# A change to a kernel

A Trainium2 kernel in raw Bass. Each change is traced through the code before it is run; then its result is given, and at the end why.

## The inputs

From the reference program:

~~~python
D_MODEL = 1024
BATCH = 1
SEQ = 512
DEPTH = 2
CHUNK = 64
N_MEM = 256
SB_HEADS = 8
SB_HEAD_DIM = 64
SB_WIDTH = SB_HEADS * SB_HEAD_DIM
SB_BLOCK = 128
CV_WIDTH = D_MODEL // 2
CV_KERNEL = 31
SC_WIDTH = D_MODEL // 2
SC_KERNEL = 3
N_BRANCH = 3
OFF_SB = 0
OFF_CV = OFF_SB + 3 * SB_WIDTH
OFF_SC = OFF_CV + 2 * CV_WIDTH
OFF_GATE = OFF_SC + 3 * SC_WIDTH
IN_WIDTH = OFF_GATE + N_BRANCH * D_MODEL
XA_HEADS = 4
XA_HEAD_DIM = D_MODEL // XA_HEADS
PEER_HEADS = 8
N_KEYS = 128
N_EXPERTS = N_KEYS * N_KEYS
PEER_KEY_DIM = 128
PEER_TOPK = 16
PEER_BLOCK = 128
kernel_name = "hybrid_sb_conformer_shortconv_peer_block"
_drawn_inputs = setup_inputs
def setup_inputs(seed: int = 0) -> dict:
    key = jax.random.key(seed)
    ks = jax.random.split(key, 24)
    f32 = jnp.float32
    nrm = lambda k, shape, s: jax.random.normal(k, shape, f32) * s
    gain = lambda k, shape: 1.0 + 0.01 * jax.random.normal(k, shape, f32)
    L, D = DEPTH, D_MODEL
    return {
        "x": jax.random.normal(ks[0], (BATCH, SEQ, D), f32),
        "mem": jax.random.normal(ks[1], (BATCH, N_MEM, D), f32),
        "norm_mix_g": gain(ks[2], (L, D)),
        "w_in": nrm(ks[3], (L, D, IN_WIDTH), D ** -0.5),
        "conv_dw_w": nrm(ks[4], (L, CV_KERNEL, CV_WIDTH), CV_KERNEL ** -0.5),
        "conv_dw_b": nrm(ks[5], (L, CV_WIDTH), 0.01),
        "conv_ln_g": gain(ks[6], (L, CV_WIDTH)),
        "conv_ln_b": nrm(ks[7], (L, CV_WIDTH), 0.01),
        "sc_w": nrm(ks[8], (L, SC_KERNEL, SC_WIDTH), SC_KERNEL ** -0.5),
        "w_branch": nrm(ks[9], (L, N_BRANCH, SB_WIDTH, D), SB_WIDTH ** -0.5),
        "b_gate": nrm(ks[10], (L, N_BRANCH * D), 0.01),
        "w_out": nrm(ks[11], (L, D, D), D ** -0.5),
        "norm_xa_g": gain(ks[12], (L, D)),
        "norm_mem_g": gain(ks[13], (L, D)),
        "xa_wq": nrm(ks[14], (L, D, D), D ** -0.5),
        "xa_wkv": nrm(ks[15], (L, D, 2 * D), D ** -0.5),
        "xa_wo": nrm(ks[16], (L, D, D), D ** -0.5),
        "norm_ffn_g": gain(ks[17], (L, D)),
        "peer_wq": nrm(ks[18], (L, D, PEER_HEADS * 2 * PEER_KEY_DIM), D ** -0.5),
        "peer_keys": nrm(ks[19], (L, PEER_HEADS, 2, N_KEYS, PEER_KEY_DIM), PEER_KEY_DIM ** -0.5),
        "peer_u": nrm(ks[20], (L, N_EXPERTS, D), D ** -0.5),
        "peer_v": nrm(ks[21], (L, N_EXPERTS, D), PEER_HEADS ** -0.5),
        "final_g": gain(ks[22], (D,)),
    }
def setup_inputs(seed=0):
    import zlib
    import numpy as np
    out = dict(_drawn_inputs(seed))
    spreads = {}
    factors = {'conv_ln_g': 3.082,
     'conv_ln_b': 3.306,
     'b_gate': 3.616,
     'norm_xa_g': 5.547,
     'norm_mem_g': 4.755,
     'final_g': 31.926,
     'norm_ffn_g': 3.615}
    for name, (base, spread) in spreads.items():
        noise = np.random.default_rng([zlib.crc32(name.encode()), seed]).standard_normal(out[name].shape)
        drawn = base * np.exp(spread * noise) if base else spread * noise
        out[name] = __import__('jax').numpy.asarray(drawn.astype(out[name].dtype))
    for name, factor in factors.items():
        out[name] = (out[name] * factor).astype(out[name].dtype)
    return out
~~~

## The kernel

This version passes the check below. Parts that the changes do not touch are left out, as marked.

~~~python
from contextlib import ExitStack
import concourse.bass as bass
from concourse import mybir
P = 128
T = 512
D = 1024
KC = D // P
LAYERS = 2
TB = T // P
N_MEM = 256
MB = N_MEM // P
SB_TILES = 4
SB_HEADS = 8
# ... lines 14 to 19 left out
NK = 128
TOPK = 16
# ... lines 22 to 29 left out
GT = P
DT = T - GT
DB = DT // P
FRONT = 12 + 8 + 12
# ... lines 34 to 36 left out
FIRST = FRONT // 4 + KC + BACK // 4
# ... lines 38 to 44 left out
assert LEAD % 2 == 0 and LEAD + DB * BLOCK + 3 == EARLY
# ... lines 46 to 51 left out
assert SEL_EARLY % GB == 0 and SELS % GB == 0
USES = FIRST + 4 * PAIRS // 4
G1 = FRONT // 4 + KC
FR = FRONT // 4 - 1
ROUNDED = [FR + KC - 1 + 7 + USES - FIRST] * 3 + [FR + 7 + USES - FIRST]
# ... lines 57 to 59 left out
F32 = mybir.dt.float32
F32R = mybir.dt.float32r
BF16 = mybir.dt.bfloat16
U32 = mybir.dt.uint32
ACT = mybir.ActivationFunctionType
ALU = mybir.AluOpType
AX = mybir.AxisListType
# ... lines 67 to 73 stand in the diff
assert len(ROW_START) == TOPK and all((i + 1) * (w + 1) > TOPK for f, n, w in SEGS for i in range(f, f + n))
def build_trunk(nc, xT, memT, par_d, const_d, front_d, gates_d, branch_d, back_d, keys_d, expert_d, up_rows, down_rows, outT):
    gate_d = nc.dram_tensor("gate_table", (DB * GROUPS, P, NK, 16), F32, kind="Internal").ap()
    early_d = nc.dram_tensor("early_gelu", (2 * EARLY, P, DT), F32, kind="Internal").ap()
    ctx = ExitStack()
    with ctx:
        def sem(name):
            return ctx.enter_context(nc.semaphore(name))
        top = [(nc.sbuf_base + 63) // 64 * 64]
        def region(size):
            at = top[0]
            top[0] += (size + 31) // 32 * 32
            return at
        def place(name, at, shape, dt):
            return nc.alloc_sbuf_tensor_at(name, [P] + list(shape), dt, offset=at)
        SLOT = [0, 1024, 2048, 3072]
        RING = 3 * 1024 + 1536
        RAW = region(RING * 4)
        raw = place("raw", RAW, [RING], F32)
        WHI, WLO = region(RING * 4), region(RING * 4)
        whi = place("whi", WHI, [RING], F32R)
        wlo = place("wlo", WLO, [RING], F32R)
# ... lines 96 to 98 left out
        h = place("h", region(KC * T * 4), [KC, T], F32)
        XHI, XLO = region(KC * T * 4), region(KC * T * 4)
        xhi = place("xhi", XHI, [KC, T], F32R)
        xlo = place("xlo", XLO, [KC, T], F32R)
        xtok = place("xtok", XHI, [KC, T], F32)[:, :, 0:GT]
        acc = place("acc", XLO, [KC, T], F32)[:, :, 0:GT]
        E = region(24 * T * 4)
# ... lines 106 to 111 stand in the diff
        xvT = place("xvT", E + 24576, [KC, N_MEM], F32)
        xkT = place("xkT", E + 32768, [KC, N_MEM], F32)
        xv = place("xv", E + 40960, [MB, D], F32)
        ohi = place("ohi", E, [KC, T], F32R)
        olo = place("olo", E + 16384, [KC, T], F32R)
        F = region(16 * T * 4)
        qT = place("qT", F, [SB_TILES, T], F32)
# ... lines 119 to 130 left out
        S = E + 65536 + 4096
        gbuf = place("gbuf", E, [2, NK, 16], F32)
        cand = place("cand", E + 16384, [PH, CAND], F32)
        onehot2 = place("onehot2", E + 24576, [HROWS, NK], F32)
        gtile = (place("gtile0", S, [DB * GROUPS, QUAD, 16], F32), place("gtile1", E + 12288, [DB * GROUPS, QUAD, 16], F32))
        act_e = place("act_e", E + 24576, [2, 2, DT], F32)
        accd = place("accd", S, [DB, D], F32)
        ubuf = place("ubuf", E + 32768, [GB, KC, GT], F32)
        vbuf = place("vbuf", E + 49152, [GB, KC, GT], F32)
        keys = place("keys", E, [LISTS, NK], F32)
        gidx = place("gidx", E + 65536, [SEL], U32)
        gsel = place("gsel", E + 65536 + 512, [SEL], F32)
        weighted = place("weighted", E + 65536 + 1024, [2, DT], F32)
        early_even = (weighted[:, 0, :], weighted[:, 1, :])
        def early(i, m):
            return early_even[m] if i % 2 == 0 else early_odd[m][:, :]
        picks2 = (place("picks0", S, [SEL], F32), place("picks1", S + 512, [SEL], F32))
        rank = place("rank", S + 1024, [2, SEL], U32)
        eidx = place("eidx", S + 2048, [3, SEL], F32)
        vals = place("vals", S + 3584, [TB, LISTS, TOPK], F32)
# ... lines 151 to 163 stand in the diff
        sg_first = place("sg_first", SQ + 3 * T * 4, [T], F32)
        def share(dt0, b):
            return sg_first[:, :] if dt0 and b == 0 else sg[:, b, :]
        pqT = place("pqT", SQ, [2, T], F32)
        rest = place("rest", SQ + 2 * T * 4, [TB, NK], F32)
        UP = region(SB_TILES * (T + 30) * 4 + (T + 2) * 4)
        upad = place("upad", UP, [SB_TILES, T + 30], F32)
        cpad = place("cpad", UP + SB_TILES * (T + 30) * 4, [T + 2], F32)
        mem = place("mem", UP, [KC, N_MEM], F32)
# ... lines 173 to 178 stand in the diff
        def up_bank(i, m):
            return {0: 0, 1: 2, EARLY - 1: 0}.get(i, 4) + m
        def acc_bank(tb, half):
            return 2 + 2 * tb + half
        def dot_col(e):
            return small[:, 8 + e % GB:9 + e % GB]
        def gelu_col(e):
# ... lines 186 to 191 left out
        OUT_BANK = (0, 1, 2, 4, 6, 3, 5, 0)
        def cst(name, w=P):
            k = CONSTS.index(name) * P
            return const[:, k:k + w]
# ... lines 196 to 198 left out
        loaded = [sem(f"loaded{s}") for s in range(4)]
        rounded = [sem(f"rounded{s}") for s in range(4)]
        split = [sem(f"split{s}") for s in range(4)]
        used = [sem(f"used{s}") for s in range(4)]
        x_loaded, par_loaded, const_loaded, mem_loaded, keys_loaded = (
            sem(n) for n in ("x_loaded", "par_loaded", "const_loaded", "mem_loaded", "keys_loaded"))
        consts_ready = sem("consts_ready")
        sq_ready, sq_used, std_ready, xf_ready, xhi_ready, xlo_ready = (
# ... lines 207 to 214 stand in the diff
            sem(n) for n in ("mu_done", "dev_ready", "dsq_ready", "var_done", "ln_std", "ln_scaled", "chi_ready", "clo_ready"))
        sc_copied, sc_cx, sc_y, shi_ready, slo_ready = (
            sem(n) for n in ("sc_copied", "sc_cx", "sc_y", "shi_ready", "slo_ready"))
        gate_sig, br_done, br_used, mlo_ready = (sem(n) for n in ("gate_sig", "br_done", "br_used", "mlo_ready"))
        kv_copied, xvt_done, xvt_copied, xq_copied = (sem(n) for n in ("kv_copied", "xvt_done", "xvt_copied", "xq_copied"))
        xs_done, xs_neg, xs_exp, xs_norm, xt_done, xt_copied, xo_done, xohi_ready, xolo_ready = (
            sem(n) for n in ("xs_done", "xs_neg", "xs_exp", "xs_norm", "xt_done", "xt_copied", "xo_done", "xohi_ready", "xolo_ready"))
        pq_copied, score_done, score_used, top_ready = (sem(n) for n in ("pq_copied", "score_done", "score_used", "top_ready"))
        pick_diff, pick_exp, pick_ready, selT_done, selT_ready = (
            sem(n) for n in ("pick_diff", "pick_exp", "pick_ready", "selT_done", "selT_ready"))
        hot_ready = sem("hot_ready")
        rows_ready, rows_free, g_copied = (sem(n) for n in ("rows_ready", "rows_free", "g_copied"))
        g_stored = [sem(f"g_stored{k}") for k in range(2)]
        early_ready = [sem(f"early_ready{s}") for s in range(2)]
        early_stored = [sem(f"early_stored{s}") for s in range(4)]
        w_ready, eh_ready, el_ready = (sem(n) for n in ("w_ready", "eh_ready", "el_ready"))
        gt_loaded = [sem(f"gt_loaded{k}") for k in range(2)]
        act_loaded = [sem(f"act_loaded{k}") for k in range(2)]
        xt_turned, xtok_hi, gidx_ready = sem("xt_turned"), sem("xtok_hi"), sem("gidx_ready")
        u_loaded = [sem(f"u_loaded{k}") for k in range(GB)]
        v_loaded = [sem(f"v_loaded{k}") for k in range(GB)]
        dot_done, coef_ready, axpy_done = sem("dot_done"), sem("coef_ready"), sem("axpy_done")
        down_done, acc_out, acc_out2, acc_turned, h_final = (sem(n) for n in ("down_done", "acc_out", "acc_out2", "acc_turned", "h_final"))
        out_ready, out_stored = sem("out_ready"), sem("out_stored")
        block = ctx.enter_context(nc.Block())
        NORMS = 4 * KC
        zps = ps[:, 4:7, :].rearrange("p a b -> p (a b)")
        @block.sync
        def _(sp_):
            eng = sp_
            eng.dma_start(h[:, :, :], xT).then_inc(x_loaded, 16)
            eng.dma_start(const[:, :], const_d).then_inc(const_loaded, 16)
            def feed(s, L, use, row, src, width=1024):
                at = eng.snap(row)
                n = eng.snap(L * USES + use)
                eng.wait_ge(split[s], n)
                eng.dma_start(raw[:, SLOT[s]:SLOT[s] + width], src[at]).then_inc(loaded[s], 16)
# ... lines 252 to 304 left out
        def _(pool):
            eng = nc.gpsimd
            def cut(s, L, use, width=1024):
                a, b = SLOT[s], SLOT[s] + width
# ... lines 309 to 311 left out
                eng.tensor_copy(whi[:, a:b], raw[:, a:b])
                pool.drain()
                eng.tensor_tensor(wlo[:, a:b], raw[:, a:b], whi[:, a:b].bitcast(F32), ALU.subtract).then_inc(split[s], 1)
            def low(s, L, count):
                a, b = SLOT[s], SLOT[s] + 1024
                pool.wait_ge(rounded[s], L * ROUNDED[s] + count)
                eng.tensor_tensor(wlo[:, a:b], raw[:, a:b], whi[:, a:b].bitcast(F32), ALU.subtract).then_inc(split[s], 1)
            def lows(L, n, done):
                with pool.Fori(0, n) as i:
                    for s in range(4):
                        low(s, L, i + (FR + (KC - 1 if s < 3 else 0) + done + 1))
# ... lines 323 to 328 stand in the diff
                with pool.Fori(1, KC) as i:
                    for s in range(3):
                        low(s, L, i + FR)
                    cut(3, L, i + FRONT // 4, width=1536)
                with pool.Fori(G1, G1 + 5) as i:
                    for s in range(4):
                        cut(s, L, i)
                lows(L, 4, 0)
                with pool.Fori(G1 + 9, G1 + 11) as i:
# ... lines 338 to 368 left out
        def _(act):
            A = nc.scalar.activation
# ... lines 371 to 373 left out
            def round_panel(s, L, use):
                act.wait_ge(loaded[s], (L * USES + use + 1) * 16)
                A(whi[:, SLOT[s]:SLOT[s] + 1024], raw[:, SLOT[s]:SLOT[s] + 1024], ACT.Copy).then_inc(rounded[s], 1)
            def norm(L, k, src, w, hi, final=None):
                for c in range(KC):
# ... lines 379 to 382 left out
                    A(sq[:, c % 2, 0:w], src(c), ACT.Square).then_inc(sq_ready, 1)
                act.wait_ge(sq_used, L * NORMS + (k + 1) * KC)
                A(std[:, 0:w], ps[:, 7, 0:w], ACT.Sqrt, scale=1.0 / D, bias=eps6).then_inc(std_ready, 1)
                for c in range(KC if hi is not None else 0):
                    norm_hi(L, k, w, hi, c)
            def norm_hi(L, k, w, hi, c):
                act.wait_ge(xf_ready, L * NORMS + k * KC + c + 1)
                A(hi[:, c, :], xf[:, c % 2, 0:w], ACT.Copy).then_inc(xhi_ready, 1)
# ... lines 391 to 402 left out
            with act.Fori(0, LAYERS) as L:
                act.wait_ge(par_loaded, (L + 1) * 16)
                norm(L, 0, lambda c: h[:, c, :], T, xhi, L * KC)
                for i in range(12):
                    panel(i % 4, L, i // 4)
                    A((qT, kT, vT)[i // 4][:, i % 4, :], ps[:, i % 4, :], ACT.Copy, scale=0.125 if i < 4 else 1.0).then_inc(qkv_copied, 1)
                    round_panel(i % 4, L, i // 4 + 1)
                for b in range(TB):
                    act.wait_ge(vt_done, L * TB + b + 1)
                    A(vtok[:, b, :], ps[:, 4 + b, :], ACT.Copy).then_inc(vt_copied, 1)
                def cv(ct):
# ... lines 414 to 416 left out
                    A(xf[:, ct % 2, :], ps[:, n % 4, :], ACT.Sigmoid).then_inc(cv_sig, 1)
# ... lines 418 to 420 left out
                def sc_copy(ct):
# ... lines 422 to 424 left out
                    A(sc_c[:, :], ps[:, n % 4, :], ACT.Copy).then_inc(sc_copied, 1)
                def sc_hi(ct):
                    act.wait_ge(sc_y, L * SB_TILES + ct + 1)
                    A(bhi[:, 8 + ct, :], yt[:, ct % 2, :], ACT.Copy).then_inc(shi_ready, 1)
                for hd in range(SB_HEADS):
                    n = L * SB_HEADS + hd + 1
                    act.wait_ge(z_done, n)
                    A(soft[:, :], zps[:, 0:ZCOLS], ACT.Abs)
                    act.drain()
# ... lines 434 to 439 stand in the diff
                    if hd < 4:
                        cv(hd)
                    next_panel(2 * hd + 1)
                    if hd >= 4 and hd != 5:
                        sc_copy(max(0, hd - 5))
                    if hd >= 6:
                        sc_hi(hd - 6)
                    if hd % 2:
                        act.wait_ge(y_done, n)
                        A(bhi[:, hd // 2, :], ps[:, 7, :], ACT.Copy).then_inc(yhi_ready, 1)
# ... lines 450 to 452 left out
                def gate(dt, b):
                    panel(b, L, FRONT // 4 + dt)
                    A(share(dt == 0, b), ps[:, b if dt else GATE_BANK0[b], :], ACT.Sigmoid, bias=pc("bg", b * KC + dt)).then_inc(gate_sig, 1)
                    if dt + 1 < KC:
                        round_panel(b, L, FRONT // 4 + dt + 1)
                for ct in range(SB_TILES):
# ... lines 459 to 461 left out
                    A(sq[:, ct % 2, :], conv[:, ct, :], ACT.Square).then_inc(dsq_ready, 1)
# ... lines 463 to 465 left out
                A(std[:, :], ps[:, 7, :], ACT.Sqrt, scale=1.0 / (SB_TILES * P), bias=eps5).then_inc(ln_std, 1)
                for ct in range(SB_TILES):
# ... lines 468 to 470 left out
                    A(bhi[:, 4 + ct, :], conv[:, ct, :], ACT.Copy).then_inc(chi_ready, 1)
# ... lines 472 to 481 left out
                def kv_copy(i):
                    panel(i % 4, L, base + i // 4)
                    A((xkT if i < 8 else xvT)[:, i % 8, :], ps[:, i % 8, 0:N_MEM], ACT.Copy).then_inc(kv_copied, 1)
# ... lines 485 to 493 left out
                def xq_copy(i):
                    panel(i % 4, L, base + 4 + i // 4)
                    A(xqT[:, i, :], ps[:, 2 + i % 2, :], ACT.Copy, scale=XA_DH ** -0.5).then_inc(xq_copied, 1)
                    round_panel(i % 4, L, base + 4 + i // 4 + 1)
                def xv_copy():
                    for m in range(MB):
                        act.wait_ge(xvt_done, L * MB + m + 1)
                        A(xv[:, m, :], ps[:, 4 + 2 * m:6 + 2 * m, :].rearrange("p a b -> p (a b)"), ACT.Copy).then_inc(xvt_copied, 1)
# ... lines 502 to 508 left out
                def xt_copies(hd):
                    act.wait_ge(xo_done, L * (XA_HEADS * 2) + hd * 2)
                    for m in range(MB):
                        act.wait_ge(xt_done, L * (XA_HEADS * MB) + hd * MB + m + 1)
                        A(probT[:, m, :], ps[:, 4 + m, :], ACT.Copy).then_inc(xt_copied, 1)
                def xo_copies(hd):
                    for c in range(2):
                        act.wait_ge(xo_done, L * (XA_HEADS * 2) + hd * 2 + c + 1)
                        A(ohi[:, 2 * hd + c, :], ps[:, 6 + c, :], ACT.Copy).then_inc(xohi_ready, 1)
# ... lines 518 to 540 left out
                for l in range(LISTS):
# ... lines 542 to 544 left out
                    A(pqT[:, l % 2, :], ps[:, l % 4, :], ACT.Copy).then_inc(pq_copied, 1)
                    round_panel(l % 4, L, base + 8 + l // 4 + 1)
                def early_pair(i, sels=()):
                    for m in range(2):
# ... lines 549 to 554 left out
                        A(early(i, m), ps[:, up_bank(i, m), 0:DT], ACT.Gelu).then_inc(early_ready[m], 1)
                        round_panel(n % 4, L, FIRST + n // 4 + 1)
                def pick_weights(t):
                    act.wait_ge(pick_diff, L * TB + t + 1)
                    A(picks2[t % 2][:, :], picks2[t % 2][:, :], ACT.Exp).then_inc(pick_exp, 1)
                def pick_turn(t):
                    act.wait_ge(selT_done, L * DB + t)
                    A(selT[:, :, :].rearrange("p a b -> p (a b)"), ps[:, 6, 0:3 * P], ACT.Copy).then_inc(selT_ready, 1)
                def row_copies(b, k):
# ... lines 564 to 566 left out
                    for q in range(2 * k, 2 * k + 2):
                        act.wait_ge(rows_free, (L * DB + b) * P + (4 * q + 4 + HROWS))
                        A(gbuf[:, y % 2, :, 4 * (q % 4):4 * (q % 4) + 4], ps[:, q % 4, :].rearrange("p (t n) -> p n t", t=4), ACT.Copy).then_inc(g_copied, 1)
                def shares(b, k):
                    act.wait_ge(hot_ready, L * (DB * HALVES) + b * HALVES + k + 1)
                    for t in range(8 * k, 8 * k + 8):
                        A(onehot1[:, t % HROWS, :], onehot1[:, t % HROWS, :], ACT.Copy, scale=selT[:, 2, t:t + 1]).then_inc(rows_ready, 1)
                def coef(e, j=0):
# ... lines 575 to 578 left out
                    A(coef_col(e), gelu_col(e), ACT.Copy, scale=gsel[:, bass.ds(at, 1)]).then_inc(coef_ready, 1)
                for i in range(LEAD):
                    early_pair(i)
                    if i == 1:
                        act.wait_ge(xt_turned, L * 2 + 1)
                        A(xtok, ps[:, 0:2, :].rearrange("p a (b n) -> p (a b) n", n=GT), ACT.Copy).then_inc(xtok_hi, 1)
# ... lines 585 to 617 left out
                def round_share(j, r):
                    act.wait_ge(w_ready, L * PAIRS + j * STEPS + (r + 1))
                    A(eh[:, r % 2, :, :], weighted[:, :, :], ACT.Copy).then_inc(eh_ready, 1)
# ... lines 621 to 624 left out
                def steps(j, first, last):
# ... lines 626 to 645 left out
                steps(L * 0, True, False)
                with act.Fori(1, PAIRS // STEPS - 1) as j:
                    steps(j, False, False)
                steps(L * 0 + (PAIRS // STEPS - 1), False, True)
                for half in range(2):
                    for tb in range(2):
                        act.wait_ge(down_done, L * (2 * DB - 1) + half * DB + tb + 1)
                        A(accd[:, tb, half * T:(half + 1) * T], ps[:, acc_bank(tb, half), :], ACT.Copy).then_inc(acc_out, 1)
            norm(LAYERS, 0, lambda c: h[:, c, :], T, None, LAYERS * KC)
        @block.vector
        def _(dve):
            V = nc.vector
            TT, TS, STT = V.tensor_tensor, V.tensor_scalar, V.scalar_tensor_tensor
            drain = dve.drain
            def panel(s, L, use):
                dve.wait_ge(used[s], L * USES + use + 1)
            def low(n):
                s = n % 4
# ... lines 664 to 674 stand in the diff
            def norm(L, k, src, w, g, lo, hi):
                dve.wait_ge(std_ready, L * 4 + k + 1)
                V.reciprocal(std[:, 0:w], std[:, 0:w])
                drain()
                def low(c):
                    dve.wait_ge(xhi_ready, L * NORMS + k * KC + c + 1)
                    TT(lo[:, c, :], xf[:, c % 2, 0:w], hi[:, c, :].bitcast(F32), ALU.subtract).then_inc(xlo_ready, 1)
                for c in range(KC):
                    if c >= 2:
                        drain()
                    STT(out=xf[:, c % 2, 0:w], in0=src(c), scalar=pc(g, c), in1=std[:, 0:w], op0=ALU.mult, op1=ALU.mult).then_inc(xf_ready, 1)
                    if c:
                        low(c - 1)
                low(KC - 1)
                drain()
            V.memset(small[:, 0:1], 1e-6).then_inc(consts_ready, 1)
            V.memset(small[:, 1:2], 1e-5).then_inc(consts_ready, 1)
            V.memset(cpad[:, 0:2], 0.0).then_inc(rows_free, HROWS)
            V.memset(upad[:, 0, 0:2], 0.0).then_inc(h_final, KC)
# ... lines 694 to 699 stand in the diff
            dve.nop(nofuse=True)
            with dve.Fori(0, LAYERS) as L:
                drain()
                dve.wait_ge(par_loaded, (L + 1) * 16)
                for ct in range(SB_TILES):
# ... lines 705 to 712 stand in the diff
                def taps(ct, lo, hi):
                    for k in range(lo, hi):
                        drain()
                        w = pc("cw", ct * CV_TAPS + k)
                        if k == 0:
                            ins = TS(conv[:, ct, :], upad[:, ct, 0:T], w, pc("cb", ct), ALU.mult, ALU.add)
                        else:
                            ins = STT(out=conv[:, ct, :], in0=upad[:, ct, k:k + T], scalar=w, in1=conv[:, ct, :], op0=ALU.mult, op1=ALU.add)
                    if hi == CV_TAPS:
                        ins.then_inc(conv_ready, 1)
                def sc(ct):
# ... lines 724 to 726 left out
                    TT(cpad[:, 2:2 + T], ps[:, x0 % 4, :], sc_c[:, :], ALU.mult).then_inc(sc_cx, 1)
                    drain()
                    TS(sc_o[:, :], cpad[:, 0:T], pc("scw", ct * SC_TAPS), None, ALU.mult)
                    for k in range(1, SC_TAPS):
                        drain()
                        STT(out=sc_o[:, :], in0=cpad[:, k:k + T], scalar=pc("scw", ct * SC_TAPS + k), in1=sc_o[:, :], op0=ALU.mult, op1=ALU.add)
                    drain()
                    TT(yt[:, ct % 2, :], ps[:, b0 % 4, :], sc_o[:, :], ALU.mult).then_inc(sc_y, 1)
                def sc_lo(ct):
                    dve.wait_ge(shi_ready, L * SB_TILES + ct + 1)
# ... lines 737 to 751 stand in the diff
                        drain()
                        sc(hd - 5)
                    if hd % 2:
                        dve.wait_ge(yhi_ready, L * SB_TILES + hd // 2 + 1)
                        TT(blo[:, hd // 2, :], ps[:, 7, :], bhi[:, hd // 2, :].bitcast(F32), ALU.subtract).then_inc(ylo_ready, 1)
                taps(3, 16, CV_TAPS)
# ... lines 758 to 762 left out
                for ct in range(SB_TILES):
                    STT(out=conv[:, ct, :], in0=ps[:, 6, :], scalar=-1.0 / (SB_TILES * P), in1=conv[:, ct, :],
                        op0=ALU.mult, op1=ALU.add).then_inc(dev_ready, 1)
                dve.wait_ge(ln_std, L + 1)
                V.reciprocal(std[:, :], std[:, :])
                drain()
                for ct in range(SB_TILES):
                    TT(conv[:, ct, :], conv[:, ct, :], std[:, :], ALU.mult).then_inc(ln_scaled, 1)
                for ct in range(SB_TILES):
                    dve.wait_ge(chi_ready, L * SB_TILES + ct + 1)
                    TT(blo[:, 4 + ct, :], conv[:, ct, :], bhi[:, 4 + ct, :].bitcast(F32), ALU.subtract).then_inc(clo_ready, 1)
                drain()
                def merge(dt, order, last, bank=(3, 4, 5), first=False):
                    total = share(first, 0)
                    for n, b in enumerate(order):
# ... lines 778 to 782 left out
                        TT(share(first, b), ps[:, bank[b], :], share(first, b), ALU.mult).then_inc(br_used, 1)
# ... lines 784 to 789 left out
                    TT(mglo[:, dt, :], total, mghi[:, dt, :].bitcast(F32), ALU.subtract).then_inc(mlo_ready, 1)
# ... lines 791 to 794 left out
                def residual(use, part=range(KC)):
                    for i in part:
                        panel(i % 4, L, use + i // 4)
                        TT(h[:, i, :], h[:, i, :], ps[:, i % 4, :], ALU.add).then_inc(h_ready, 1)
# ... lines 799 to 804 left out
                def softmax(hd):
# ... lines 806 to 809 left out
                    TS(small[:, a:a + 4], small[:, a + 16:a + 20], -1.0, None, ALU.mult).then_inc(xs_neg, 1)
# ... lines 811 to 813 left out
                    for tb in range(TB):
                        TS(prob[:, hd % 2, tb * N_MEM:(tb + 1) * N_MEM], prob[:, hd % 2, tb * N_MEM:(tb + 1) * N_MEM],
                           small[:, a + 24 + tb:a + 25 + tb], None, ALU.mult).then_inc(xs_norm, 1)
                for hd in range(XA_HEADS + 1):
                    if hd < XA_HEADS:
                        softmax(hd)
                    if hd:
                        for c in range(2 * hd - 2, 2 * hd):
                            dve.wait_ge(xohi_ready, L * KC + c + 1)
                            TT(olo[:, c, :], ps[:, 6 + c % 2, :], ohi[:, c, :].bitcast(F32), ALU.subtract).then_inc(xolo_ready, 1)
# ... lines 824 to 868 left out
                def pick_gaps(t):
# ... lines 870 to 872 left out
                    TT(p3, p3, small[:, 40:48].unsqueeze(2).to_broadcast([P, PH, TOPK]), ALU.subtract).then_inc(pick_diff, 1)
# ... lines 874 to 884 left out
                for l in range(LISTS):
# ... lines 886 to 892 left out
                    for tb in range(TB):
                        V.max_index(inds[:, tb, l, 1:9], vals[:, tb, l, 0:8], scores[tb]).then_inc(score_used, 1)
# ... lines 895 to 936 left out
                def onehots(b, k):
                    at = 8 * k % HROWS
                    dve.wait_ge(rows_free, (L * DB + b) * P + (8 * k + 8))
                    for q, hot in ((1, onehot2), (0, onehot1)):
                        ins = TT(hot[:, at:at + 8, :], selT[:, q, 8 * k:8 * k + 8].unsqueeze(2).to_broadcast([P, 8, NK]),
                                 cst("iota").unsqueeze(1).to_broadcast([P, 8, NK]), ALU.is_equal)
                    ins.then_inc(hot_ready, 1)
# ... lines 944 to 980 left out
                for r in range(PAIRS):
# ... lines 982 to 985 left out
                    if r == 0:
                        for m in range(2):
                            hold(early_ready[m], (L + 1) * EARLY - 1)
                        TT(by_group(weighted[:, :, :]), by_group(weighted[:, :, :]), gates, ALU.mult).then_inc(w_ready, 1)
                    elif r == 1:
                        for m in range(2):
                            dve.wait_ge(early_ready[m], (L + 1) * EARLY)
                            ins = TT(by_group(weighted[:, m:m + 1, :]), by_group(early_odd[m][:, :].unsqueeze(1)), gates[:, m:m + 1], ALU.mult)
                        ins.then_inc(w_ready, 1)
                    else:
                        dve.wait_ge(act_loaded[k], (L * (STORED // 2) + r // 2) * 16)
                        TT(by_group(weighted[:, :, :]), by_group(act_e[:, k, :, :]), gates, ALU.mult).then_inc(w_ready, 1)
# ... lines 998 to 1002 left out
                    TT(el[:, k, :, :], weighted[:, :, :], eh[:, k, :, :].bitcast(F32), ALU.subtract).then_inc(el_ready, 1)
# ... lines 1004 to 1008 left out
                for half in range(2):
# ... lines 1010 to 1013 left out
                    V.tensor_copy(accd[:, 2, half * T:(half + 1) * T], ps[:, acc_bank(2, half), :]).then_inc(acc_out2, 1)
                for c in range(KC):
                    dve.wait_ge(acc_turned, L * KC + c + 1)
                    TT(h[:, c, :], h[:, c, :], ps[:, OUT_BANK[c], :], ALU.add).then_inc(h_final, 1)
# ... lines 1018 to 1020 left out
            for c in range(KC):
                STT(out=h[:, c, :], in0=h[:, c, :], scalar=pc("fin_g", c), in1=std[:, :], op0=ALU.mult, op1=ALU.mult).then_inc(out_ready, 1)
        @block.tensor
        def _(pe):
            MM, TR = nc.tensor.matmul, nc.tensor.transpose
            def linear(s, L, use, out, ahi, alo, chunks=range(KC), w0=0, done=None, part=None, each=None, t0=0):
                part = part or range(len(chunks))
                if part[0] == 0:
                    pe.wait_ge(split[s], L * USES + use + 1)
                for i in part:
# ... lines 1031 to 1034 left out
                    for n, (w, x) in enumerate(((whi, ahi), (whi, alo), (wlo, ahi))):
                        ins = MM(out, w[:, a:a + P], x[:, c, t0:], start=(i == 0 and n == 0), stop=(i == len(chunks) - 1 and n == 2))
                if part[-1] == len(chunks) - 1:
                    ins.then_inc(used[s] if done is None else done, 1)
            def two_linears(L, use, ahi, alo, ready):
                for s in range(2):
                    pe.wait_ge(split[s], L * USES + use + 1)
                for c in range(KC):
                    pe.wait_ge(xlo_ready, ready + (c + 1))
                    for s in range(2):
                        a = SLOT[s] + c * P
                        for n, (w, x) in enumerate(((whi, ahi), (whi, alo), (wlo, ahi))):
                            ins = MM(ps[:, s, :], w[:, a:a + P], x[:, c, :], start=(c == 0 and n == 0), stop=(c == KC - 1 and n == 2), skip_group_check=True)
                        if c == KC - 1:
                            ins.then_inc(used[s], 1)
            def norm(L, k, w):
                for c in range(KC):
                    pe.wait_ge(sq_ready, L * NORMS + k * KC + c + 1)
                    MM(ps[:, 7, 0:w], cst("ones"), sq[:, c % 2, 0:w], start=(c == 0), stop=(c == KC - 1)).then_inc(sq_used, 1)
# ... lines 1054 to 1058 left out
            with pe.Fori(0, LAYERS) as L:
# ... lines 1060 to 1069 left out
                for b in range(TB):
                    for t in range(SB_TILES):
                        ins = TR(ps[:, 4 + b, t * P:(t + 1) * P], vT[:, t, b * P:(b + 1) * P], cst("ident"))
                    ins.then_inc(vt_done, 1)
                pe.wait_ge(vt_copied, (L + 1) * TB)
                def front(n, part=range(KC)):
                    if part[0]:
# ... lines 1077 to 1084 left out
                    linear(n % 4, L, 3 + n // 4, ps[:, n % 4, :], xhi, xlo, part=part)
                for hd in range(SB_HEADS):
                    r, tile = 64 * (hd % 2), hd // 2
                    pe.wait_ge(a_ready, L * SB_HEADS + hd)
                    for sb in range(TB):
                        z = zps[:, ZO[sb]:ZO[sb] + ZW[sb]]
                        MM(z, kT[r:r + 64, tile, sb * P:(sb + 1) * P], qT[r:r + 64, tile, sb * P:T], start=(sb != 3), stop=False, skip_group_check=True)
                        ins = MM(z[:, 0:P], identb[:, :], negmaskb[:, :], start=False, stop=False, skip_group_check=True)
# ... lines 1093 to 1104 stand in the diff
                    pe.wait_ge(ylo_ready, L * SB_TILES + tile)
                    for sb in range(TB):
                        ins = MM(ps[r:r + 64, 7, sb * P:T], vtok[:, sb, hd * 64:(hd + 1) * 64], soft[:, ZO[sb]:ZO[sb] + ZW[sb]],
                                 start=(sb == 0), stop=(sb == TB - 1), skip_group_check=True)
                    ins.then_inc(y_done, 1)
                for n in range(16, 20):
                    front(n)
                def branch(dt, b, bank, last=2, each=None):
                    linear(3, L, dt + FRONT // 4, ps[:, bank, :], bhi, blo, range(4 * b, 4 * b + 4), 4 * b, None if b == last else br_done, each=each)
                pe.wait_ge(sc_y, L * SB_TILES + 3)
                linear(0, L, FRONT // 4, ps[:, GATE_BANK0[0], :], xhi, xlo)
                linear(1, L, FRONT // 4, ps[:, GATE_BANK0[1], :], xhi, xlo)
                pe.wait_ge(conv_ready, (L + 1) * SB_TILES)
                for ct in range(SB_TILES):
                    ins = MM(ps[:, 6, :], cst("ones"), conv[:, ct, :], start=(ct == 0), stop=(ct == SB_TILES - 1))
                ins.then_inc(mu_done, 1)
                linear(2, L, FRONT // 4, ps[:, GATE_BANK0[2], :], xhi, xlo)
# ... lines 1122 to 1124 left out
                for ct in range(SB_TILES):
                    pe.wait_ge(dsq_ready, L * SB_TILES + ct + 1)
                    MM(ps[:, 7, :], cst("ones"), sq[:, ct % 2, :], start=(ct == 0), stop=(ct == SB_TILES - 1)).then_inc(var_done, 1)
# ... lines 1128 to 1171 left out
                def xa_scores(hd):
                    pe.wait_ge(xs_exp, (L * XA_HEADS + hd) * TB)
                    pe.wait_ge(xq_copied, L * KC + 2 * hd + 2)
                    for tb in range(TB):
                        for c in range(2):
                            ins = MM(ps[:, tb // 2, (tb % 2) * N_MEM:(tb % 2 + 1) * N_MEM],
                                     xqT[:, 2 * hd + c, tb * P:(tb + 1) * P], xkT[:, 2 * hd + c, :], start=(c == 0), stop=(c == 1))
                    ins.then_inc(xs_done, 1)
                def xa_turn(hd):
                    pe.wait_ge(xs_norm, (L * XA_HEADS + hd + 1) * TB)
                    pe.wait_ge(xt_copied, L * (XA_HEADS * MB) + hd * MB)
                    for m in range(MB):
                        for tb in range(TB):
                            a = tb * N_MEM + m * P
                            ins = TR(ps[:, 4 + m, tb * P:(tb + 1) * P], prob[:, hd % 2, a:a + P], cst("ident"))
                        ins.then_inc(xt_done, 1)
                def xa_out(hd):
                    pe.wait_ge(xt_copied, L * (XA_HEADS * MB) + (hd + 1) * MB)
                    pe.wait_ge(xolo_ready, L * KC + 2 * hd)
                    for c in range(2):
                        for m in range(MB):
                            ins = MM(ps[:, 6 + c, :], xv[:, m, (2 * hd + c) * P:(2 * hd + c + 1) * P], probT[:, m, :], start=(m == 0), stop=(m == MB - 1))
                        ins.then_inc(xo_done, 1)
# ... lines 1195 to 1198 left out
                for m in range(MB):
                    for c in range(KC):
                        ins = TR(ps[:, 4 + 2 * m + c // 4, (c % 4) * P:(c % 4 + 1) * P], xvT[:, c, m * P:(m + 1) * P], cst("ident"))
                    ins.then_inc(xvt_done, 1)
# ... lines 1203 to 1245 left out
                def score(l):
# ... lines 1247 to 1249 left out
                    for tb in range(TB):
                        ins = MM(ps[:, 4 + l % 4, tb * NK:(tb + 1) * NK], pqT[:, l % 2, tb * P:(tb + 1) * P], keys[:, l, :], start=True, stop=True)
                    ins.then_inc(score_done, 1)
# ... lines 1253 to 1258 left out
                def turn_gathered(n, x):
                    for c in range(KC):
                        ins = TR(ps[:, 2 * n + c // 4, (c % 4) * P:(c % 4 + 1) * P], x[:, c, 0:GT].bitcast(F32), cst("ident"))
                    ins.then_inc(xt_turned, 1)
# ... lines 1263 to 1266 left out
                def turn(t):
                    pe.wait_ge(pick_ready, L * DB + t)
                    for q in range(3):
                        ins = TR(ps[:, 6, q * P:(q + 1) * P], eidx[:, q, :], cst("ident"))
                    ins.then_inc(selT_done, 1)
# ... lines 1272 to 1302 left out
                def down(r, parity, use, first=False, last=False):
                    pe.wait_ge(el_ready, L * PAIRS + r + 1)
                    for m in range(2):
                        s = 2 * parity + m
                        pe.wait_ge(split[s], L * USES + use + (FIRST + PAIRS // 2 + 1))
                        for half in range(2):
                            a = SLOT[s] + half * T
                            for tb in range(DB):
                                w = slice(tb * P, (tb + 1) * P)
                                for q, (x, v) in enumerate(((eh, whi), (eh, wlo), (el, whi))):
                                    ins = MM(ps[:, acc_bank(tb, half), :], x[:, parity, m, w], v[:, a:a + T],
                                             start=(first and m == 0 and q == 0), stop=(last and m == 1 and q == 2), skip_group_check=True)
                                if last and m and (half, tb) != (1, DB - 1):
                                    ins.then_inc(down_done, 1)
                        ins.then_inc(used[s], 1)
# ... lines 1318 to 1325 left out
                for c in range(KC):
# ... lines 1327 to 1331 left out
                    for t in range(TB):
                        ins = TR(ps[:, OUT_BANK[c], t * P:(t + 1) * P], accd[:, t - 1, c * P:(c + 1) * P] if t else acc[:, c, :], cst("ident"))
                    ins.then_inc(acc_turned, 1)
            norm(LAYERS, 0, T)
def kernel(**inputs):
# ... lines 1337 to 1339 left out
    a = {k: np.ascontiguousarray(v) for k, v in inputs.items()}
    def rows(w):
# ... lines 1342 to 1344 left out
        return np.ascontiguousarray(w.transpose(*range(n), n + 2, n + 1, n, n + 3)).reshape(*lead, N // P, P, K)
# ... lines 1346 to 1353 left out
    par = np.concatenate([
        cols(a["norm_mix_g"]), cols(a["norm_xa_g"]), cols(a["norm_mem_g"]), cols(a["norm_ffn_g"]),
        a["conv_dw_w"].reshape(LAYERS, CV_TAPS, SB_TILES, P).transpose(0, 3, 2, 1).reshape(LAYERS, P, -1),
        cols(a["conv_dw_b"]), cols(a["conv_ln_g"]), cols(a["conv_ln_b"]),
        a["sc_w"].reshape(LAYERS, SC_TAPS, SB_TILES, P).transpose(0, 3, 2, 1).reshape(LAYERS, P, -1),
        cols(a["b_gate"]), np.stack([a["final_g"].reshape(KC, P).T] * LAYERS)], axis=2)
# ... lines 1360 to 1367 stand in the diff
    experts = np.concatenate(u_v, axis=1)
    data = {
        "xT": a["x"][0].T.reshape(KC, P, T).transpose(1, 0, 2),
        "memT": a["mem"][0].T.reshape(KC, P, N_MEM).transpose(1, 0, 2),
        "par": par,
        "const": const,
        "front": np.concatenate([w_in[:, 0:12], cv, sc], axis=1).reshape(L * FRONT, P, D),
        "gates": gate.reshape(L * GATES, P, D),
        "branch": branch.reshape(L * KC, P, 12 * P),
        "back": np.concatenate([rows(a[n]) for n in ("w_out", "xa_wkv", "xa_wq", "xa_wo", "peer_wq")], axis=1).reshape(L * BACK, P, D),
# ... lines 1378 to 1384 left out
    for name, v in data.items():
        v = np.ascontiguousarray(v)
        arrays[f"in_{name}"] = v
        args.append(nc.dram_tensor(f"in_{name}", v.shape, mybir.dt.from_np(v.dtype), kind="ExternalInput").ap())
# ... lines 1389 to 1392 left out
~~~

## The check

Each version is built for the chip and then run in the instruction-level simulator with its race detector on. The run must end, and the outputs must be finite and agree with the reference within bounds. A version can fail by a data race, a semaphore race, a deadlock, NaN or inf, wrong values, a read of memory that it has not written, or a refusal by the build. The simulator fills memory that was never written with NaN and refuses most reads of bytes that still belong to an earlier tile.

## Change 1, to the kernel above

~~~diff
--- before.py
+++ after.py
@@ -67,7 +67,8 @@
 ZW = [T - P * sb for sb in range(TB)]
 ZO = [0, 512, 1024, 896]
 ZCOLS = sum(ZW)
-CONSTS = ("ident", "ones", "negones", "tri", "iota", "negmask", "steps")
+SP_PARTS = (slice(ZO[1], ZCOLS), slice(0, ZO[1]))
+CONSTS = ("ident", "ones", "iota", "negmask", "steps")
 SEGS = ((0, 1, 16), (1, 2, 8), (3, 4, 4), (7, 8, 2), (15, 1, 1))
 ROW_START = [16 * g + r * w for g, (_, n, w) in enumerate(SEGS) for r in range(n)]
 CAND = sum(n * w for _, n, w in SEGS)
@@ -106,6 +107,7 @@
         bhi = place("bhi", E, [12, T], F32R)
         blo = place("blo", E + 12 * T * 4, [12, T], F32R)
         sp = place("sp", E + 4 * T * 4, [ZCOLS], F32)
+        splo = place("splo", E + 4 * T * 4, [ZCOLS], F32R)
         soft = place("soft", E + 16 * T * 4, [ZCOLS], F32)
         mhi = place("mhi", E + 8192, [KC, N_MEM], F32R)
         mlo = place("mlo", E + 16384, [KC, N_MEM], F32R)
@@ -151,13 +153,16 @@
         inds = place("inds", S + 7680, [TB, LISTS, 1 + TOPK], U32)
         eh = place("eh", E, [2, 2, DT], F32R)
         el = place("el", E + 2 * 2 * DT * 4, [2, 2, DT], F32R)
-        const = place("const", region(6 * 512 + 128), [6 * P + 2 * TOPK], F32)
+        const = place("const", region(4 * 512 + 128), [4 * P + 2 * TOPK], F32)
         fifteen = place("fifteen", region(32), [1], U32)
         identb = place("identb", region(256), [P], BF16)
         negmaskb = place("negmaskb", region(256), [P], BF16)
         par = place("par", region(PAR_COLS * 4), [PAR_COLS], F32)
-        std = place("std", region(T * 4), [T], F32)
+        STD = region(T * 4)
+        std = place("std", STD, [T], F32)
         SQ = region(4 * T * 4)
+        assert SQ == STD + T * 4
+        sphi = place("sphi", STD, [ZCOLS], F32R)
         sq = place("sq", SQ, [2, T], F32)
         xf = place("xf", SQ + 2 * T * 4, [2, T], F32)
         sg = place("sg", SQ, [3, T], F32)
@@ -173,6 +178,8 @@
         lookup = place("lookup", UP, [2, 2 * TOPK, TOPK], F32)
         dinds = place("dinds", UP + 4096, [4, TOPK], F32)
         small = place("small", region(64 * 4), [64], F32)
+        negones = place("negones", region(P * 4), [P], F32R)
+        tri = place("tri", region(P * 4), [P], F32R)
         assert top[0] <= nc.sbuf_usable_end, (top[0], nc.sbuf_usable_end)
         onehot1 = place("onehot1", SQ, [HROWS, NK], F32)
         ps = ctx.enter_context(nc.psum_tensor("ps", [P, 8, T], F32))
@@ -207,8 +214,8 @@
             sem(n) for n in ("sq_ready", "sq_used", "std_ready", "xf_ready", "xhi_ready", "xlo_ready"))
         h_ready = sem("h_ready")
         qkv_copied, vt_done, vt_copied = sem("qkv_copied"), sem("vt_done"), sem("vt_copied")
-        z_done, ln_ready, sp_ready, c_done, a_ready, y_done = (
-            sem(n) for n in ("z_done", "ln_ready", "sp_ready", "c_done", "a_ready", "y_done"))
+        z_done, ln_ready, sp_ready, sphi_ready, splo_ready, c_done, a_ready, y_done = (
+            sem(n) for n in ("z_done", "ln_ready", "sp_ready", "sphi_ready", "splo_ready", "c_done", "a_ready", "y_done"))
         yhi_ready, ylo_ready = sem("yhi_ready"), sem("ylo_ready")
         cv_sig, cv_u, conv_ready = sem("cv_sig"), sem("cv_u"), sem("conv_ready")
         mu_done, dev_ready, dsq_ready, var_done, ln_std, ln_scaled, chi_ready, clo_ready = (
@@ -323,6 +330,9 @@
             with pool.Fori(0, LAYERS) as L:
                 for s in range(4):
                     cut(s, L, L * 0)
+                with pool.Fori(1, FRONT // 4) as i:
+                    for s in range(4):
+                        low(s, L, i)
                 for s in range(3):
                     cut(s, L, FRONT // 4)
                 cut(3, L, FRONT // 4, width=1536)
@@ -434,6 +444,9 @@
                     A(soft[:, :], soft[:, :], ACT.Exp, scale=-1.0)
                     act.drain()
                     A(soft[:, :], soft[:, :], ACT.Ln, bias=1.0).then_inc(ln_ready, 1)
+                    for k, part in enumerate(SP_PARTS):
+                        act.wait_ge(sp_ready, 2 * n - 1 + k)
+                        A(sphi[:, part], sp[:, part], ACT.Copy).then_inc(sphi_ready, 1)
                     next_panel(2 * hd)
                     act.wait_ge(c_done, n)
                     A(soft[:, :], zps[:, 0:ZCOLS], ACT.Exp).then_inc(a_ready, 1)
@@ -664,11 +677,6 @@
                 a = SLOT[s]
                 dve.wait_ge(rounded[s], L * ROUNDED[s] + (FR + (KC - 1 if s < 3 else 0) + 7 + n // 4 + 1))
                 TT(wlo[:, a:a + 1024], raw[:, a:a + 1024], whi[:, a:a + 1024].bitcast(F32), ALU.subtract).then_inc(split[s], 1)
-            def front_low(n):
-                s = n % 4
-                a = SLOT[s]
-                dve.wait_ge(rounded[s], L * ROUNDED[s] + n // 4)
-                TT(wlo[:, a:a + 1024], raw[:, a:a + 1024], whi[:, a:a + 1024].bitcast(F32), ALU.subtract).then_inc(split[s], 1)
             def hold(s_, n):
                 dve.wait_ge(s_, n)
                 dve.nop(nofuse=True)
@@ -694,6 +702,8 @@
             V.memset(base_col, 0.0)
             V.memset(fifteen[:, :], 15)
             dve.wait_ge(const_loaded, 16)
+            TS(negones[:, :], cst("ones"), -1.0, None, ALU.mult)
+            TS(tri[:, :], cst("negmask"), 0.0, -1.0, ALU.is_lt, ALU.mult)
             V.tensor_copy(identb[:, :], cst("ident")).then_inc(consts_ready, 1)
             V.tensor_copy(negmaskb[:, :], cst("negmask")).then_inc(consts_ready, 1)
             dve.wait_ge(x_loaded, 16)
@@ -705,8 +715,6 @@
                     V.memset(upad[:, ct, 0:CV_TAPS - 1], 0.0)
                 V.memset(cpad[:, 0:SC_TAPS - 1], 0.0)
                 norm(L, 0, lambda c: h[:, c, :], T, "mix_g", xlo, xhi)
-                for n in range(4, 16):
-                    front_low(n)
                 def cv(ct):
                     dve.wait_ge(cv_sig, L * SB_TILES + ct + 1)
                     TT(upad[:, ct, 30:30 + T], ps[:, (2 * ct) % 4, :], xf[:, ct % 2, :], ALU.mult).then_inc(cv_u, 1)
@@ -737,15 +745,17 @@
                     TT(blo[:, 8 + ct, :], yt[:, ct % 2, :], bhi[:, 8 + ct, :].bitcast(F32), ALU.subtract).then_inc(slo_ready, 1)
                 for hd in range(SB_HEADS):
                     dve.wait_ge(ln_ready, L * SB_HEADS + hd + 1)
-                    STT(out=sp[:, :], in0=zps[:, 0:ZCOLS], scalar=0.0, in1=soft[:, :], op0=ALU.max, op1=ALU.add).then_inc(sp_ready, 1)
-                    front_low(12 + 2 * hd + 4)
+                    for part in SP_PARTS:
+                        STT(out=sp[:, part], in0=zps[:, part], scalar=0.0, in1=soft[:, part], op0=ALU.max, op1=ALU.add).then_inc(sp_ready, 1)
+                    for k, part in enumerate(SP_PARTS):
+                        dve.wait_ge(sphi_ready, (L * SB_HEADS + hd) * 2 + (k + 1))
+                        TT(splo[:, part], sp[:, part], sphi[:, part].bitcast(F32), ALU.subtract).then_inc(splo_ready, 1)
                     if hd == 5:
                         sc(0)
                     if hd >= 1:
                         taps((hd - 1) // 2, *((0, 16) if (hd - 1) % 2 == 0 else (16, CV_TAPS)))
                     if hd < 4:
                         cv(hd)
-                    front_low(12 + 2 * hd + 5)
                     if hd >= 6:
                         sc_lo(hd - 6)
                     if hd >= 6:
@@ -1093,12 +1103,14 @@
                     ins.then_inc(z_done, 1)
                     front(2 * hd)
                     front(2 * hd + 1, range(0, 4))
-                    pe.wait_ge(sp_ready, L * SB_HEADS + hd + 1)
                     for sb in range(TB - 1, -1, -1):
+                        pe.wait_ge(splo_ready, (L * SB_HEADS + hd) * 2 + (1 if sb else 2))
                         z = zps[:, ZO[sb]:ZO[sb] + ZW[sb]]
                         for sj in range(sb + 1, TB):
-                            MM(z[:, ZW[sb] - ZW[sj]:], cst("negones"), sp[:, ZO[sj]:ZO[sj] + ZW[sj]], start=False, stop=False, skip_group_check=True)
-                        ins = MM(z, cst("tri"), sp[:, ZO[sb]:ZO[sb] + ZW[sb]], start=False, stop=True, skip_group_check=True)
+                            for x in (sphi, splo):
+                                MM(z[:, ZW[sb] - ZW[sj]:], negones[:, :], x[:, ZO[sj]:ZO[sj] + ZW[sj]], start=False, stop=False, skip_group_check=True)
+                        for x in (sphi, splo):
+                            ins = MM(z, tri[:, :], x[:, ZO[sb]:ZO[sb] + ZW[sb]], start=False, stop=x is splo, skip_group_check=True)
                     ins.then_inc(c_done, 1)
                     front(2 * hd + 1, range(4, KC))
                     pe.wait_ge(a_ready, L * SB_HEADS + hd + 1)
@@ -1360,8 +1372,7 @@
     i = np.arange(P, dtype=np.float32)
     low = (i[:, None] >= i[None, :]).astype(np.float32)
     const = np.concatenate([
-        np.eye(P, dtype=np.float32), np.ones((P, P), np.float32), -np.ones((P, P), np.float32),
-        -low, np.tile(i, (P, 1)), low * np.float32(-1e30),
+        np.eye(P, dtype=np.float32), np.ones((P, P), np.float32), np.tile(i, (P, 1)), low * np.float32(-1e30),
         np.tile(np.float32(ROW_START), (P, 1)), np.tile(i[:TOPK], (P, 1))], axis=1)
     L = LAYERS
     u_v = np.roll(rows(a["peer_u"].transpose(0, 2, 1)), -2 * HELD, axis=1), a["peer_v"].reshape(L, NK, P, D)
~~~

### Trace

1. Hunks in order.
 - `CONSTS` loses "negones" and "tri"; `SP_PARTS` is added.
 - `splo` (F32R) lies on the bytes of `sp`.
 - `const` shrinks from 6*P to 4*P plus 32 columns; `sphi` (1280 columns) lies on `std` and the start of `SQ`.
 - `negones` and `tri` become F32R tiles.
 - New semaphores `sphi_ready`, `splo_ready`.
 - Pool gains a `low` loop for uses 1 to 7.
 - ACT makes `sphi` in two parts.
 - DVE loses `front_low`, both definition and calls; it gains two TS set-ups, a two-part STT, and a TT into `splo`.
 - PE runs hi and lo matmuls on the z banks 4 to 6.
 - The host constant array drops two blocks.

2. Constants. The host array is now ident, ones, iota, low*-1e30, then 16+16 columns. `cst` gives offsets 0, 128, 256, 384, 512, in the same order, and the width 4*128+32 matches `const`. `TS(tri[:, :], cst("negmask"), 0.0, -1.0, ALU.is_lt, ALU.mult)`: where low is 1, -1e30 < 0 gives 1, times -1 gives -1. Elsewhere the value is -0.0, is_lt gives 0, and the result is a zero. This equals the old `-low`. `negones` is 1 times -1. Both TS follow `dve.wait_ge(const_loaded, 16)`. Unseen lines could still name the removed constants; the printed ones do not.

3. Are negones and tri visible to PE? They carry no increment, but the two `tensor_copy` lines that increment `consts_ready` follow them on DVE, which the Trainium skill's PSUM page calls a strict FIFO queue. `identb` and `negmaskb`, set by those same copies, are PE operands in the z matmuls of the same head, ahead of the first `tri` read. PE's wait on `consts_ready` is in left-out lines; the increments it counts are unchanged, and the new writes come earlier than the last two.

4. Space. `const` goes from 3200 to 2176 bytes, minus 1024; the two new tiles add 512 each. The net is zero. `std` takes 2048 bytes, a multiple of 32, so `SQ == STD + T * 4` holds.

5. What shares the bytes of `sphi`? It spans 5120 bytes: all of `std` and SQ+0 to SQ+3071. That covers `sq[:,0]` and half of `sq[:,1]`; also parts of `sg`, `pqT`, and `onehot1`. `xf` starts at SQ+4096, so the Sigmoid in `cv` is clear. Could `sc_c`, `sc_o`, or `yt` be there? `SQ` is defined after the left-out placement lines 119 to 130, and every printed placement from SQ onward is listed, so none is placed through SQ.
 Before the first write: the norm's `sq` reads by PE finish before ACT's `sq_used` wait, and DVE's reads of `std` precede its first STT, whose `sp_ready` ACT waits on. After the last read: ACT waits `c_done`, attached to the last PE matmul, before `dsq` squares, the LN `std` Sqrt, or the gates. Clear on both sides.

6. Semaphore counts. For L=0, hd=0, n=1: ACT waits sp_ready 1 then 2; DVE waits sphi_ready 1 then 2; PE waits splo_ready 1 for sb 3, 2, 1 and 2 for sb 0. For L=0, hd=4, n=5: 9 and 10 on all three. For L=1, hd=7, n=16: 31 and 32 on all three. Each semaphore has one incrementing engine, and its increments follow that engine's order.

7. Part boundaries. ZO=[0,512,1024,896], ZW=[512,384,256,128]. Part 0 is 512:1280, holding sb 1 (512:896), sb 3 (896:1024), sb 2 (1024:1280). Part 1 is 0:512, sb 0. For sb=1, the sj terms are 2 and 3, all in part 0, so count 1 suffices. For sb=0 the own block needs count 2. The operands agree with the waits.

8. Does PE write a z bank that DVE still reads? Count 1 comes from the TT after both STTs on DVE, and sb 3, 2, 1 write only banks 5 and 6. Bank 4 is written after count 2. ACT's Abs of all three banks ended before `ln_ready`. The Trainium skill's PSUM page makes two engines in one bank and quadrant an error; here every such pair is ordered. The accumulation flags are start=False as before, so `has_written` from the z matmuls stays.

9. `splo` in place over `sp`: the TT reads `sp[:, part]` and writes the same elements, after ACT's read of that part (sphi_ready). DVE's own STT-to-TT dependence runs through sp_ready and sphi_ready, so pipelining does not expose stale data. Next head's STT waits `ln_ready`, behind ACT's `z_done` wait, which PE signals after finishing the previous head's splo reads. ACT's `sphi` overwrite likewise follows its own earlier `c_done` wait. `sp` ends at E+13312, below `bhi[:,8]` at E+16384; `bhi[:,4:8]` is written after the heads.

10. Operands. All matmul pairs are F32R with F32R, with DVE or ACT writing the rounded type. Largest N is 512, one bank. Weights are -1 and 0, so hi plus lo restores `sp` to far better than the bound. GpSimd reads `raw` and `whi` in SBUF only.

11. Removed `front_low`: n ran over 4 to 15, then 16 to 31, so use n//4 was 1 to 7 for each slot, waiting rounded >= L*ROUNDED+n//4. Pool's `low(s, L, i)` with i in 1..7 waits the same counts and increments `split[s]` as often. FR is 7, so the later `i + FR` counts still line up. `rounded` comes after ACT's panel wait on `used`, so PE has left the old `wlo`; `feed` waits `split` before overwriting `raw`. Cross-core sharing on Pool does not arise: each element stays in its partition.

12. Can Pool's new position hang? The cuts for use 8 now follow use 7's lows, and `feed` for use 8 waits for those splits anyway. Rounding goes 4 to 15 then upward with the heads, matching Pool's i-then-s order, though next_panel's body is left out.

13. Can ACT's new wait hang? At head hd ACT waits DVE's STT before `next_panel(2*hd)`. DVE must have finished head hd-1: `cv(hd-1)`, `sc`, `sc_lo`, and yhi waits, whose signals from ACT all come in head hd-1 or earlier. At hd=6, DVE's `sc(1)` needs `sc_copy(1)`, issued by ACT in hd=6, before ACT's head 7 wait. The old DVE order already limited the roundings that this tail could need to those of head hd-1. No cycle appears.

14. DVE neighbours: with `front_low` gone, `cv(hd)` is followed by `sc_lo`, and the next `taps` begins with `drain()`. `sc` after hd 5 has its own drain. At hd=5 `sc(0)` follows the TT, whose output it does not read.

15. Weighing: no step ends in a fault. The riskiest access is `sphi` over `std` and `sq`; it is closed by the `sp_ready` wait in front and `act.wait_ge(c_done, n)` behind. Residual doubt lies in left-out users of removed constants and the unseen next_panel and front waits. The forecast is a pass.

Verdict before the run: it passes the check (chance of passing: 86 in 100).

### Result

The version passed the check.

## Why change 1 passed

A near version read memory that it had not written, or went out of bounds:

~~~text
RuntimeError: Attempt to read data for sbuf tensor const_106 (id: 63) accessed memory that's potentially conflicting with
  - sums_107 (line 89, 
~~~

From that version to this one (the hunks that bear on the fault; 3 others are left out):

~~~diff
--- before.py
+++ after.py
@@ -154,8 +154,5 @@
         eh = place("eh", E, [2, 2, DT], F32R)
         el = place("el", E + 2 * 2 * DT * 4, [2, 2, DT], F32R)
-        CONST = region(6 * 512 + 128)
-        const = place("const", CONST, [6 * P + 2 * TOPK], F32)
-        sums = place("sums", CONST + CONSTS.index("negones") * 512, [2 * P], F32R)
-        negones, tri = sums[:, 0:P], sums[:, P:2 * P]
+        const = place("const", region(4 * 512 + 128), [4 * P + 2 * TOPK], F32)
         fifteen = place("fifteen", region(32), [1], U32)
         identb = place("identb", region(256), [P], BF16)
@@ -182,4 +179,6 @@
         dinds = place("dinds", UP + 4096, [4, TOPK], F32)
         small = place("small", region(64 * 4), [64], F32)
+        negones = place("negones", region(P * 4), [P], F32R)
+        tri = place("tri", region(P * 4), [P], F32R)
         assert top[0] <= nc.sbuf_usable_end, (top[0], nc.sbuf_usable_end)
         onehot1 = place("onehot1", SQ, [HROWS, NK], F32)
@@ -704,5 +703,6 @@
             V.memset(fifteen[:, :], 15)
             dve.wait_ge(const_loaded, 16)
-            V.tensor_copy(sums[:, :], cst("negones", 2 * P))
+            TS(negones[:, :], cst("ones"), -1.0, None, ALU.mult)
+            TS(tri[:, :], cst("negmask"), 0.0, -1.0, ALU.is_lt, ALU.mult)
             V.tensor_copy(identb[:, :], cst("ident")).then_inc(consts_ready, 1)
             V.tensor_copy(negmaskb[:, :], cst("negmask")).then_inc(consts_ready, 1)
~~~

The easiest place to break was the pair of F32R stationary operands. The new type is obtained by giving them bytes of their own: `negones = place("negones", region(P * 4), [P], F32R)` and the same for `tri`. The two TS lines compute them from `cst("ones")` and `cst("negmask")`, ahead of the two copies that raise `consts_ready`, so PE reads them under the names that wrote them. `const` is never written after its load.

The near version placed `sums` inside `const` and filled it with `V.tensor_copy(sums[:, :], cst("negones", 2 * P))`. Its message refuses a read of `const_106` as potentially conflicting with `sums_107`. The rule, from the check's text and this message: most reads through one name are refused while bytes that they read still belong to another tile. The message does not name the instruction. It may be a later read of `const` rather than the `tensor_copy` itself, since an in-place TT from `sp` into `splo` has the same shape as that copy and passes. Which read it was stays open: `cst("ident")`, for one, lies outside the columns of `sums`.

The other overlays survive, likely because the next read of the overwritten bytes under the old name follows a fresh write: the STT refills `sp`, and Sqrt refills `std`. Ordering is by `sp_ready` and `sphi_ready` before and `c_done` after.

On a chip. No chip run of this version is shown, and a pass in the simulator leaves that open.

The trace in hindsight. Steps 2 to 4 decided it: the constants have the right values, are written before their signal and own their bytes. Steps 5 and 9 close the two remaining overlays.

Step 14 is false in "`cv(hd)` is followed by `sc_lo`": `cv` runs only for hd 0 to 3 and `sc_lo` only for hd 6 and 7, so no head has both. The drains it cites still hold.

Step 3 rested on PE's left-out `consts_ready` wait; steps 12 and 13 on the left-out `next_panel`. The pass settles these for the simulator, along with step 2's doubt over unseen users of the removed constants.

To carry over. When a constant is re-typed for the PE by overlaying a second tile on part of a loaded one, check whether the first tile is still read under its old name without a rewrite; here separate tiles avoided the refusal.
